# A change to a kernel

A Trainium2 kernel in raw Bass. Each change is traced through the code before it is run; then its result is given, and at the end why.

## The inputs

From the reference program:

~~~python
D_MODEL = 2048
BATCH = 1
SEQ = 256
DEPTH = 2
GRID_W = 64
CTX_LEN = 256
HEAD_DIM = 128
Q_BLOCK = 128
ROPE_BASE = 10000.0
EPS = 1e-6
NEG_INF = -1e30
A_HEADS = 8
A_QK_DIM = 64
A_V_DIM = 128
B_HEADS = 8
B_KV_HEADS = 2
WINDOW = 128
NBAND = (WINDOW + Q_BLOCK - 1) // Q_BLOCK
PAD = NBAND * Q_BLOCK
BAND = (2 * NBAND + 1) * Q_BLOCK
C_HEADS = 8
C_KV_HEADS = 2
D_HEADS = 8
D_Q_RANK = 512
D_KV_RANK = 256
D_NOPE = 128
D_ROPE = 64
D_V = 128
A_Q = A_HEADS * 2 * A_QK_DIM
A_K = A_HEADS * 2 * A_QK_DIM
A_V = A_HEADS * A_V_DIM
A_IN = A_Q + A_K + A_V
B_Q = B_HEADS * HEAD_DIM
B_K = B_KV_HEADS * HEAD_DIM
B_V = B_KV_HEADS * HEAD_DIM
B_IN = B_Q + B_K + B_V
C_Q = C_HEADS * HEAD_DIM
C_K = C_KV_HEADS * HEAD_DIM
C_V = C_KV_HEADS * HEAD_DIM
C_IN = C_Q + C_K + C_V
D_IN = D_Q_RANK + D_KV_RANK + D_ROPE
MIX_WIDTH = A_HEADS * A_V_DIM + B_HEADS * HEAD_DIM
EVEN_IN = A_IN + B_IN + MIX_WIDTH
ODD_IN = C_IN + D_IN + MIX_WIDTH
N_EVEN = (DEPTH + 1) // 2
N_ODD = DEPTH // 2
def setup_inputs(seed=0):
    out = dict(first_inputs(seed))
    for name, value in second_inputs(seed + 1).items():
        if name != "x":
            out[name + "_2"] = value
    return out
def setup_inputs(seed=0):
    import zlib
    import numpy as np
    out = dict(_drawn_inputs(seed))
    spreads = {}
    factors = {'b_mod': 8.0,
     'norm_g': 8.0,
     'final_g': 2.796,
     'a_lam_q1': 8.0,
     'a_lam_k1': 3.128,
     'a_lam_q2': 200.0,
     'a_lam_k2': 3.507,
     'a_sub_g': 8.0,
     'b_sink': 8.0,
     'c_q_g': 8.0,
     'c_k_g': 8.0,
     'd_q_a_g': 8.0,
     'd_kv_a_g': 8.0,
     'd_w_q_b': 4.572,
     'norm_g_2': 3.874,
     'b_mod_2': 3.98,
     'na_rpb_2': 200.0,
     'pool_scale_2': 15.185,
     'rw_w2_2': 8.0,
     'rw_a0_2': 2.677,
     'rw_k_k_2': 158.101,
     'rw_k_a_2': 4.757,
     'rw_lnx_g_2': 64.0,
     'rw_lnx_b_2': 200.0}
    for name, (base, spread) in spreads.items():
        noise = np.random.default_rng([zlib.crc32(name.encode()), seed]).standard_normal(out[name].shape)
        drawn = base * np.exp(spread * noise) if base else spread * noise
        out[name] = jnp.asarray(drawn.astype(out[name].dtype))
    for name, factor in factors.items():
        out[name] = (out[name] * factor).astype(out[name].dtype)
    return out
~~~

## The kernel

This version passes the check below. Parts that the changes do not touch are left out, as marked.

~~~python
import numpy as np
import concourse.bass as bass
from concourse import mybir
from concourse.alu_op_type import AluOpType as ALU
from contextlib import ExitStack
P = 128
D = 2048
KT = D // P
NL = 256
NC = 256
T = NC + NL
COLS = 256
EPS = 1e-6
LNX_EPS = 64e-5
GRID = 64
# ... lines 16 to 18 left out
def rope_tables(dim):
# ... lines 20 to 23 left out
    col = (pos % GRID).astype(np.float32)
    ang = np.concatenate([inv[:, None] * row[None], inv[:, None] * col[None]], 0).astype(np.float32)
# ... lines 26 to 54 left out
        before = (i[:, None] < i[None, :CH]) if d == 0 else (i[:, None] > i[None, :CH])
# ... lines 56 to 69 left out
def resets():
    m = np.ones((P, T), np.float32)
    m[:, ::CH] = 0.0
    return m
def panels(w, cols=None):
    w = np.asarray(w)
    if cols is not None:
        w = w[:, cols]
# ... lines 78 to 86 left out
def lay_out(i):
# ... lines 88 to 91 left out
    a["ng"] = tiled(np.stack([i["norm_g"][0], i["norm_g"][1], i["norm_g_2"][0], i["final_g"], i["final_g_2"]]))
# ... lines 93 to 126 left out
    a["c_mat"] = np.stack([np.eye(P, dtype=np.float32), np.ones((P, P), np.float32), block_ones(64)], 1)
# ... lines 128 to 138 left out
        self.sem, self.n = sem, 0
# ... lines 140 to 147 left out
class Fast:
    def __init__(self, f, kind, j, landed, low, top, sums, b, t, banks, cols, dst, work, same, sums_used, n_sum):
# ... lines 150 to 152 left out
        self.banks, self.cols, self.dst, self.work = banks, cols, dst, work
# ... lines 154 to 159 left out
class Norm:
    def __init__(self, tiles, n, cols, out, g, sq, r, banks):
        self.tiles, self.n, self.cols, self.out, self.g = tiles, n, cols, out, g
        self.sq, self.r, self.banks = sq, r, banks
def spread(counts, n):
    total, ends, done, at = sum(counts), [0] * n, 0, 0
# ... lines 166 to 172 left out
def build(nc, A, out):
# ... lines 174 to 177 left out
    with ctx:
        def sb(name, shape):
            return ctx.enter_context(nc.sbuf_tensor(name, shape, f32))
        def sem(name):
            return ctx.enter_context(nc.semaphore(name))
        spill = nc.dram_tensor("x_aside", (P, KT, NL), f32, kind="Internal").ap()
        xl = sb("x_latent", [P, KT, NL])
        xc = sb("x_context", [P, KT, NC])
# ... lines 186 to 189 left out
        ident, ones, head_ones = (mats[:, n, :] for n in range(3))
# ... lines 191 to 193 left out
        gain2 = sb("gain2", [P, KT])
# ... lines 195 to 199 left out
        ng = sb("ng", [P, KT, 5])
# ... lines 201 to 209 left out
        ps = ctx.enter_context(nc.psum_tensor("ps", [P, 8, 512], f32))
# ... lines 211 to 217 left out
        WK = 13440
# ... lines 219 to 224 left out
        lsq = z(WK, 2, 512)
        lacc = z(WK + 1024, 512)
        lr = z(WK + 1536, 512)
        lr2 = z(WK + 2048, 512)
# ... lines 229 to 235 left out
        xlf = xl[:, :, :].rearrange("p a t -> p (a t)")
# ... lines 237 to 245 left out
        s_pass = sem("s_pass")
        s_evac = [sem("s_evac0"), sem("s_evac1")]
        s_mrows = sem("s_mrows")
        s_mrow = sem("s_mrow")
        s_mcol = sem("s_mcol")
        s_mod = sem("s_mod")
        s_lsq = sem("s_lsq")
        s_lsu = sem("s_lsu")
        s_lacc = sem("s_lacc")
        s_lsum = sem("s_lsum")
# ... lines 256 to 261 stand in the diff
        s_dve = sem("s_dve")
        s_cexp = sem("s_cexp")
        s_cond = sem("s_cond")
        s_sq = sem("s_sq")
        s_sqused = sem("s_sqused")
        s_ms = sem("s_ms")
        s_rms = sem("s_rms")
        s_normed = sem("s_normed")
        s_rot = sem("s_rot")
        s_roped = sem("s_roped")
        s_sc = sem("s_sc")
# ... lines 273 to 455 left out
        for at, (name, j) in enumerate(ring):
# ... lines 457 to 524 left out
        for hd in range(8):
            for q in range(4):
                nk = NC if q < 2 else T
# ... lines 528 to 532 left out
        for hd in range(8):
            for q in range(4):
                nk = NC if q < 2 else T
# ... lines 536 to 541 left out
        for hd in range(8):
            for q in range(2):
                cols = slice(q * P, (q + 1) * P)
                g = hd // 4
                unit("c", nk=T, scale=P ** -0.5, out=y256[:, hd, cols], sets=[[(q_c[:, hd, cols], k_c[:, g, :])]],
                     v=[v_c[:, t, g * P:(g + 1) * P] for t in range(4)])
                unit("d", nk=T, scale=192 ** -0.5, out=y256[:, 8 + hd, cols],
                     sets=[[(qn[:, hd, cols], kn[:, hd, :]), (qp[:, hd // 2, cols], kpeh[:, hd % 2, :])]],
                     v=[v_d[:, t, hd * P:(hd + 1) * P] for t in range(4)])
        for pair in range(8):
            for q, hd in ((0, 2 * pair), (0, 2 * pair + 1), (1, 2 * pair), (1, 2 * pair + 1)):
                cols, r = slice(q * P, (q + 1) * P), 64 * (hd % 2)
                unit("n", nk=T, scale=64 ** -0.5, out=y256[r:r + 64, hd // 2, cols], dv=64, vrow=r,
                     pair_out=y256[:, hd // 2, cols],
                     bias=rpb[:, 2 - 2 * q:6 - 2 * q, hd, :], mask="bias",
                     sets=[[(q_n[r:r + 64, hd // 2, cols], k_n[r:r + 64, hd // 2, :])]],
# ... lines 558 to 576 left out
        def head_units(tiles, gs, sq, r, banks):
            return [Norm(tiles=[t], n=P, cols=T, out=[t], g=[g], sq=sq, r=r, banks=banks) for t, g in zip(tiles, gs)]
# ... lines 579 to 584 left out
        norm("d1", [Norm(tiles=[cq[:, t, :] for t in range(4)], n=512, cols=NL, out=[cq[:, t, :] for t in range(4)],
                         g=[dg[:, t:t + 1] for t in range(4)], sq=z(6656, 4, 512), r=z(8704, 2, 512), banks=(5,))])
        norm("d2", [Norm(tiles=[ckv[:, t, :] for t in range(2)], n=256, cols=T, out=[ckv[:, t, :] for t in range(2)],
# ... lines 588 to 598 left out
        def pair_view(t, n):
            return t[:, n, :].rearrange("p (a t) -> p a t", t=T)[:, :, NC:T]
        rope_units("a", [pair_view(qk_a, n) for n in range(8)], 64)
        rope_units("b", [pair_view(q_b, n) for n in range(4)] + [pair_view(k_b, 0)], 128)
        rope_units("c", [q_c[:, 2 * n:2 * n + 2, :] for n in range(4)] + [k_c[:, :, NC:T]], 128)
        rope_units("dk", [kpe[:, :, NC:T]], 64)
# ... lines 605 to 649 left out
        def half_rows(hf):
            return slice(64 * hf, 64 * hf + 64)
# ... lines 652 to 660 left out
        late_t = [h[:, 2 * n:2 * n + 2, 0:NC] for n in range(3)]
# ... lines 662 to 667 left out
        lsq3, lacc3, lr3 = z(15296, 2, NL), z(15808, NL), z(16064, NL)
        def quarters(x, hk):
            return x[:, 0:hk, 0:P], x[:, 0:hk, P:NL], x[:, hk:2 * hk, 0:P], x[:, hk:2 * hk, P:NL]
        h_parts = quarters(h[:, :, NC:T], 8)
        h_sums = h[:, 0:8, 0:P], h[:, 0:8, P:NC], h[:, 8:16, P:NC], h[:, 8:16, 0:P]
        y_parts = [quarters(y256[:, 8 * b:8 * b + 8, :], 4) for b in range(3)]
        y_sums = []
        for b, at in enumerate((0, 10240, 15296)):
# ... lines 676 to 692 left out
        def add_fast(kind, j, landed, low, top, sums, b, t, banks, cols, dst, work, same, sums_used, pool=False):
            n_sum[0] += 0 if pool else 1
            fasts.append(Fast(len(fasts), kind, j, landed, low, top, sums, b, t, banks, cols, dst, work, same, sums_used,
# ... lines 696 to 771 left out
        def _(sp):
# ... lines 773 to 798 left out
            sp.dma_start(xl[:, :, :], A["x"]).then_inc(s_x0l, 16)
# ... lines 800 to 813 left out
            for n in fetch_order:
                slot, after, src, cols = loads[n]
# ... lines 816 to 822 left out
                for half in range(2):
                    sp.dma_start(fast_slots[slot][:, half * cols:half * cols + cols], src[:, half * cols:half * cols + cols])\
                        .then_inc(s_gw[slot], 16)
            for n in range(4):
                sp.wait_ge(s_out, 4 * (n + 1))
                sp.dma_start(out[:, 4 * n:4 * n + 4, :], xl[:, 4 * n:4 * n + 4, :]).then_inc(s_end, 16)
            sp.wait_ge(s_end, 16 * 4)
        @block.gpsimd
        def _(pool):
            loads = [(cond, A["cond"], s_first), (sel, A["c_sel"], s_small), (bmod, A["bmod"], s_small), (ng, A["ng"], s_small),
                     (mats[:, 0:3, :], A["c_mat"], s_small), (rope, A["c_rope"], s_const),
                     (hg, A["hg"], s_const), (dg, A["dg"], s_const), (rwp, A["rwp"], s_const)]
            for dst, src, landed in loads:
                pool.dma_start(dst[tuple(slice(None) for _ in dst.shape)], src).then_inc(landed, 16)
            pool.dma_start(sink[:, :], A["sink"].broadcast_to([P, 8])).then_inc(s_const, 16)
            pool.dma_start(lamv[:, :, :], A["lam"].rearrange("(o a) b -> o a b", o=1).broadcast_to([P, 4, 64]))\
# ... lines 839 to 844 left out
            pool.dma_start(xl[:, :, :], A["x"]).then_inc(s_x, 16)
# ... lines 846 to 851 left out
            pool.dma_start(spill, xl[:, :, :]).then_inc(s_spill, 16)
# ... lines 853 to 866 left out
            for it in range(8):
# ... lines 868 to 872 left out
                for n in range(20):
                    if n >= 8:
                        pool.wait_ge(s_pp, 20 * it + n - 7)
                    tt(am[:, n % 8, :, :, :], dsb[:, :, n % 4, :, :],
                       lvm[:, n // 4:n // 4 + 1, :].rearrange("p (a b) t -> p a b t", a=1).broadcast_to([P, 2, 2, CH]),
# ... lines 878 to 885 left out
                for d in range(2):
                    tt(fas[:, d, :].rearrange("p (c t) -> p c t", t=CH), far[:, d, 0, :].rearrange("p (c t) -> p c t", t=CH),
                       dprev[:, d, :].rearrange("p (c o) -> p c o", o=1).broadcast_to([P, 8, CH]), ALU.mult)
                for d in range(2):
                    last = tt(frs[:, d, :].rearrange("p (c t) -> p c t", t=CH),
                              far[:, d, 1, NC:T].rearrange("p (c t) -> p c t", t=CH),
                              dprev[:, d, 4:8].rearrange("p (c o) -> p c o", o=1).broadcast_to([P, 4, CH]), ALU.mult)
# ... lines 893 to 904 left out
            pool.dma_start(xl[:, :, :], spill).then_inc(s_x2, 16)
        CONST = 16 * 6
        @block.tensor
        def _(pe):
# ... lines 909 to 938 left out
            def mod_cols(m):
# ... lines 940 to 942 left out
                for n in range(2):
                    last = nc.tensor.transpose(ps[:, col_bank(m), COLS + n * P:COLS + (n + 1) * P],
                                               mrow[:, m % 2, n * P:(n + 1) * P], ident)
                last.then_inc(s_mcol, 1)
            def sources(s, j):
                if s.src is None:
                    return [h[:, k, (0 if s.kind in ("cm", "tm") else NC):T] for k in range(KT)]
# ... lines 950 to 1011 left out
            def head_sum(name, n):
# ... lines 1013 to 1015 left out
                for k in range(len(u.tiles)):
                    pe.wait_ge(s_sq, q + k + 1)
                    mm(ps[:, norm_bank(u, i), 0:u.cols], ones, u.sq[:, (q + k) % u.sq.shape[1], 0:u.cols], start=(k == 0),
                       stop=(k == len(u.tiles) - 1)).then_inc(s_sqused, 1)
            def attend(name, beside, also=lambda i: None):
# ... lines 1021 to 1023 left out
                for i in range(n + 3):
# ... lines 1025 to 1031 left out
                    elif i < n:
# ... lines 1033 to 1038 left out
                        for si, ops in enumerate(u.sets):
                            bank = 2 + si if len(u.sets) == 2 else 2 + g % 2
                            for k, (a, b) in enumerate(ops):
                                last = mm(ps[:, bank, 0:u.nk], a, b, start=(k == 0), stop=(k == len(ops) - 1))
# ... lines 1043 to 1045 left out
                    if 2 <= i <= n + 1:
# ... lines 1047 to 1050 left out
                        for t in range(u.nk // P):
                            last = nc.tensor.transpose(ps[:, 4, t * P:(t + 1) * P], e_b[:, g % 2, 0, t * P:(t + 1) * P], ident)
# ... lines 1053 to 1078 left out
            def rw_passes(it, xs):
                for x in xs:
# ... lines 1081 to 1090 left out
                    for k in range(KT):
                        halves.wait(m, k)
                        last = mm(to, halves.rows(k)[:, m * P:(m + 1) * P], h[:, k, NC * n:T],
# ... lines 1094 to 1099 left out
            def late_passes(panels, each):
                for c in panels:
# ... lines 1102 to 1108 left out
                    for n in range(2):
                        for k in range(KT):
                            halves.wait(n, k)
                            last = mm(ps[:, LATE_BANK[c], n * NL:(n + 1) * NL], halves.rows(k)[:, n * P:(n + 1) * P], h[:, k, NC:T],
# ... lines 1113 to 1142 left out
            def rw_blocks(it):
                for x in range(2):
                    for tok in range(4):
                        for d in range(2):
                            for hf in range(2):
                                for hd in range(2):
                                    c = slice(tok * P + 64 * hf, tok * P + 64 * hf + 64)
# ... lines 1150 to 1153 left out
            def rw_transpose(it, q):
                src = kvs[:, 1, :] if q == 0 else fbk[:, (q - 1) % 2, (q - 1) // 2, :]
                for t in range(4):
                    last = nc.tensor.transpose(ps[:, 7, t * P:(t + 1) * P], src[:, t * P:(t + 1) * P], ident)
                last.then_inc(s_tr, 1)
            def rw_keys(it, hd):
                for tok in range(4):
                    for d in range(2):
                        for hf in range(2):
                            c = slice(tok * P + 64 * hf, tok * P + 64 * hf + 64)
# ... lines 1164 to 1167 left out
            def rw_reads(it, hd):
                for x in range(2):
                    for tok in range(2):
                        for d in range(2):
                            for hf in range(2):
                                c = slice(NC + tok * P + 64 * hf, NC + tok * P + 64 * hf + 64)
# ... lines 1174 to 1178 left out
            def turn(it, n):
# ... lines 1180 to 1185 left out
                for hd in range(2):
                    last = nc.tensor.transpose(ps[:, 7, hd * P:(hd + 1) * P],
                                               xx[:, 0, n % 4, hd, :, :].rearrange("p d t -> p (d t)"), ident)
# ... lines 1189 to 1255 left out
            def rw_own(i, last_start):
                for d, (tok, hf) in enumerate(steps(i)):
                    r = half_rows(hf)
                    for hd in range(2):
                        last = mm(ps[r, 7, 64 * hd:64 * hd + 64], mak[r, tok, hd, d, :], btk[r, 0, tok, half_rows(hd)],
                                  start=(hd == 0), stop=last_start, skip_group_check=True)
                return last
            def rw_out_state(i, d, first):
                tok, hf = steps(i)[d]
                c0 = (tok - 2) * P + 64 * hf
                for hd in range(2):
                    mm(ps[half_rows(hd), 4, c0:c0 + 64], state[:, d, half_rows(hd)], frs[:, d, c0:c0 + 64],
                       start=first, stop=False, skip_group_check=True)
            def rw_out_own(i, d):
                tok, hf = steps(i)[d]
                c0, r = (tok - 2) * P + 64 * hf, half_rows(hf)
                for hd in range(2):
                    mm(ps[half_rows(hd), 4, c0:c0 + 64], us_[r, half_rows(hd)], mr[r, 0, tok - 2, hd, d, :],
                       start=False, stop=False, skip_group_check=True)
                    last = mm(ps[half_rows(hd), 4, c0:c0 + 64], btk[r, 0, tok, half_rows(hd)], mr[r, 1, tok - 2, hd, d, :],
                              start=False, stop=True, skip_group_check=True)
                return last
            def rw_recur(it, passes=iter(()), feed=None):
# ... lines 1279 to 1284 left out
                for d in range(2):
                    mm(ps[:, 5 + d, 0:P], ident, zeros, start=True, stop=True)
                for i in range(8):
                    ds = steps(i)
                    if i >= 1:
# ... lines 1290 to 1292 left out
                        for d, (tok, hf) in enumerate(ds):
                            last = mm(ps[half_rows(hf), 7, 0:P], fas[:, d, tok * P + 64 * hf:tok * P + 64 * hf + 64],
                                      state[:, d, :], start=False, stop=True, skip_group_check=True)
# ... lines 1296 to 1337 left out
            def product(F, n):
                f = F.f
                (a11, a12, _, a22), (s1, s2, s3, s4), (b11, _, b21, b22), (t1, t2, t3, t4) = F.a, F.s, F.b, F.t
                left, right, bank = ((a11, b11, 0), (s2, t2, 1), (s3, t3, 2), (s1, t1, 3), (a12, b21, 0), (a22, t4, 2),
# ... lines 1342 to 1378 left out
                for tb in range(2 if F.kind in ("a_v", "n_v") else 1):
                    for k in range(F.hk):
                        if F.kind in ("a_v", "n_v"):
                            c = slice(tb * P, tb * P + P)
                            last = mm(ps[:, F.banks[bank], c], right[:, k, c], left[:, k, :], start=(n < 4 and tb == 0 and k == 0),
                                      stop=(k == F.hk - 1), skip_group_check=True)
                        else:
                            last = mm(ps[:, F.banks[bank], 0:F.cols], left[:, k, :], right[:, k, :], start=(n < 4 and k == 0),
                                      stop=(k == F.hk - 1), skip_group_check=True)
                        if n == 4 and tb == 0 and k == 0 and f < merge_from:
                            last.then_inc(s_half[ring_slot[place[F.kind, F.j]]], 1)
                last.then_inc(s_prod, 1)
            def fast_panel(name, j, between=lambda n: None):
                F = by_panel[name, j]
                for n in range(7):
                    product(F, n)
                    if n == 0 and mod_before(name, j) is not None:
                        mod_cols(mod_before(name, j))
                    between(n)
                if mod_after(name, j) is not None and (name, j) != ("wo0", 7):
                    mod_rows(mod_after(name, j))
# ... lines 1400 to 1405 stand in the diff
                        pe.wait_ge(s_wlow[b], 16)
                        pe.wait_ge(s_wtop[b], 16)
                pe.wait_ge(s_hc, k + 1)
                pe.wait_ge(s_hl, k + 1)
                for c in cs:
                    rows = (low_slots if k < 8 else top_slots)[7 + c // 2][:, k % 8 * COLS + c % 2 * P:k % 8 * COLS + c % 2 * P + P]
                    last = mm(ps[:, c, :], rows, h[:, k, :], start=(k == 0), stop=(k == KT - 1))
                    if k == KT - 1:
                        last.then_inc(s_front, 1)
            pe.wait_ge(s_cond, 1)
# ... lines 1416 to 1418 left out
            for e in range(2):
                for n in range(2):
                    last = mm(ps[:, 4 + e, 0:NL], ones, facc[e][:, n * NL:(n + 1) * NL], start=(n == 0), stop=(n == 1))
# ... lines 1422 to 1455 left out
            pe.wait_ge(s_bias, 16)
            attend("b", beside("b"), lambda i: head_sum("a", 7) if i == 1 else None)
            run(project("gate0", [4]))
            evacuated(passes_to("gate0"))
            for j in range(5, 8):
                fast_panel("gate0", j)
            quarters_taken(by_panel["gate0", 7])
            run(project("wo0", [0], gates="gate0"))
            evacuated(passes_to("wo0"))
            for j in range(1, 8):
# ... lines 1466 to 1475 stand in the diff
                if n >= 1:
                    head_sum("c1", n - 1)
            run(value)
            pe.wait_ge(s_hc, 2 * KT)
            value = project("c_k")
            run(value, 8)
            head_sum("c1", 3)
            run(value)
            value = project("c_v")
            run(value, 8)
# ... lines 1486 to 1498 left out
            evacuated(passes_to("d_v"))
            pe.wait_ge(s_roped, rope_base["dq"] + 2)
            pe.wait_ge(s_kpe, 2)
            attend("d", beside("d"))
            run(project("gate1", range(4, 8)))
            value = project("wo1", gates="gate1")
            run(value, KT)
            pe.wait_ge(s_lacc, 14 + 7)
            for n in range(2):
                last = mm(ps[:, 5, 0:NL], ones, lacc2[:, n * NL:(n + 1) * NL], start=(n == 0), stop=(n == 1))
# ... lines 1509 to 1518 stand in the diff
            for j in range(4):
                fast_panel("n_k", j)
            for j in range(N_FAST):
                fast_panel("n_v", j)
            quarters_taken(by_panel["n_v", N_FAST - 1])
            run(project("n_v", range(N_FAST, 4)))
            evacuated(passes_to("n_v"))
            attend("n", beside("n"))
            def pooled(n):
                g = n % 4
# ... lines 1529 to 1562 left out
                rw_recur(it, rw_passes(it + 2, (0, 1)) if it < 6 else late_passes([[0, 1], [3, 4]][it - 6], 2),
                         it + 1 if it < 7 else None)
            rw_mean(7)
            pe.wait_ge(s_lgate, 4)
            product(fasts[merge_from], 0)
            rw_variance(7)
            pe.wait_ge(s_lgate, 5)
            for n in range(1, 7):
                product(fasts[merge_from], n)
            pe.wait_ge(s_yc, 16)
            for F in fasts[merge_from + 1:]:
# ... lines 1574 to 1582 stand in the diff
            def mod_copy(m):
                act.wait_ge(s_mrows, m + 1)
                if m >= 2:
                    act.wait_ge(s_mcol, m - 1)
                f(mrow[:, m % 2, :], ps[:, 7, 0:COLS], ACT.Copy).then_inc(s_mrow, 1)
            def take(name, js=None):
                s = segs[name]
                for j in js if js is not None else range(s.n):
                    for n in range(s.nt):
                        q = pass_no[name, j, n]
                        act.wait_ge(s_pass, q + 1)
# ... lines 1594 to 1611 left out
            def residual_squares(name, sums, parts, js=range(8)):
                s = segs[name]
                for t in range(2 * js[0], 2 * js[-1] + 2):
# ... lines 1615 to 1617 left out
                    if t == 0 and sums[1] > 0:
                        act.wait_ge(s_lsum, sums[1])
                    if t >= 3:
                        act.wait_ge(s_lacc, sums[0] + t - 2)
                    for c, (x, scaled) in enumerate(parts):
                        o = (lacc if t == 0 else lsq[:, t % 2, :])[:, c * NL:(c + 1) * NL]
                        if scaled:
                            last = f(o, x[:, t, :], ACT.Square, scale=ng[:, t, 3:4])
# ... lines 1626 to 1631 left out
            def layer_root(n, c0, c1, r=lr):
                act.wait_ge(s_lms, n)
                f(r[:, c0:c1], r[:, c0:c1], ACT.Sqrt).then_inc(s_lrt, 1)
            def shift(l, t, who, e):
                act.wait_ge(s_hs, e + 1)
                v = h[:, t, 0:NC] if who == 1 else h[:, t, NC:T]
                f(v, v, ACT.Identity, bias=modc[:, l, t, who:who + 1]).then_inc(s_hc if who == 1 else s_hl, 1)
# ... lines 1639 to 1657 left out
            def square(name, n):
                u, q = norms[name][n], norm_sq[name][n]
                depth = u.sq.shape[1]
                for k, t in enumerate(u.tiles):
                    if q + k >= depth:
                        act.wait_ge(s_sqused, q + k - depth + 1)
                    f(u.sq[:, (q + k) % depth, 0:u.cols], t, ACT.Square).then_inc(s_sq, 1)
            def root(name, n):
                u, i = norms[name][n], norm_base[name][n]
                r = u.r[:, i % 2, 0:u.cols]
                act.wait_ge(s_ms, i + 1)
                f(r, r, ACT.Sqrt).then_inc(s_rms, 1)
            def attend(name, beside, also=lambda i: None):
# ... lines 1671 to 1673 left out
                for i in range(n + 3):
# ... lines 1675 to 1677 left out
                    if i < n:
# ... lines 1679 to 1682 left out
                        for si in range(len(u.sets)):
                            bank = 2 + si if len(u.sets) == 2 else 2 + g % 2
                            src = ms_b[:, g % 2, 0:u.nk] if u.mask is not None else ps[:, bank, 0:u.nk]
# ... lines 1686 to 1726 left out
            def rw_decays(it, d):
# ... lines 1728 to 1732 left out
                f(far[:, d, 1, NC:T], incl[:, NC:T], ACT.Exp, scale=-DECAY)
# ... lines 1734 to 1801 left out
            def keep_first(F):
# ... lines 1803 to 1805 left out
                f(F.work[0], ps[:, F.banks[0], 0:F.cols], ACT.Copy).then_inc(s_m1, 1)
            def part(F, n):
                v = ps[:, F.banks[n], 0:F.cols]
# ... lines 1809 to 1834 left out
            def first_squares(j):
                for t in (2 * j, 2 * j + 1):
# ... lines 1837 to 1839 left out
                    f(lsq[:, t % 2, 0:NC], xc[:, t, :], ACT.Square)
                    f(lsq[:, t % 2, NC:T], xl[:, t, :], ACT.Square).then_inc(s_lsq, 1)
# ... lines 1842 to 1854 left out
            for m in range(16):
                for p in FIRST_TILES.get(m - 1, ()):
                    for t in (2 * p, 2 * p + 1):
                        for who in (1, 0):
                            shift(0, t, who, e)
                            e += 1
                mod_copy(m)
                if m == 0:
                    layer_root(1, 0, 512)
            for p in FIRST_TILES[15]:
                for t in (2 * p, 2 * p + 1):
                    for who in (1, 0):
                        shift(0, t, who, e)
# ... lines 1868 to 1914 left out
                act.wait_ge(s_c11, F.f + 1)
                f(gate_t, gate_c, ACT.Tanh, scale=0.5).then_inc(s_gtanh, 1)
            run(residual_squares("wo0", (0, 0), [(xc, False), (xl, False)], [0]))
            f(warm[:, :], sel[:, 0:1], ACT.Sqrt)
            for j in range(1, 8):
                F = by_panel["wo0", j]
                keep_first(F)
                if j >= 2:
                    first_squares(j - 1)
                first_quarter(F)
# ... lines 1925 to 1931 stand in the diff
                    e += 1
                if who == 0:
                    copy_after("wo0", 7)
            def query_square(n):
                b, q = pass_no["c_q", n, 1] % 2, pass_no["c_q", n, 1]
                act.wait_ge(s_evac[b], q // 2 + 1)
                act.wait_ge(s_evac[1 - b], (q - 1) // 2 + 1)
                square("c1", n)
            value = take("c_q")
            for n in range(4):
# ... lines 1942 to 1994 left out
            for n in range(8):
                next(value)
                if n >= 3:
                    act.wait_ge(s_lacc, 14 + n - 2)
                f(lacc2 if n == 0 else lsq2[:, n % 2, :], xcf[:, 512 * n:512 * (n + 1)], ACT.Square).then_inc(s_lsq, 1)
            run(value)
            for t, _ in enumerate(residual_squares("wo1", (14 + 7, 2), [(xl, False), (xl, True)])):
                if t == 0:
                    layer_root(3, 0, NL, lrc)
                if 2 <= t <= 9:
# ... lines 2005 to 2012 stand in the diff
            copy_after("wo1", 7)
            run(take("n_q"))
            for name, js in (("n_k", range(4)), ("n_v", range(N_FAST))):
                for j in js:
                    keep_first(by_panel[name, j])
                    first_quarter(by_panel[name, j])
                    copy_after(name, j)
            run(take("n_v", range(N_FAST, 4)))
            attend("n", beside("n", take))
            run(gate_tanh("gate_n", range(3)))
# ... lines 2023 to 2041 left out
            def squares(j):
                for t in (2 * j, 2 * j + 1):
# ... lines 2044 to 2046 left out
                    f(lacc3 if t == 0 else lsq3[:, t % 2, :], xl[:, t, :], ACT.Square).then_inc(s_lsq, 1)
# ... lines 2048 to 2051 left out
                if j >= 1:
                    keep_first(by_panel["mg", j])
                first_quarter(by_panel["mg", j])
                other_quarters(by_panel["mg", j])
                keep_first(by_panel["br", j])
                first_quarter(by_panel["br", j])
            for j in range(8):
                keep_first(by_panel["out", j])
                if j == 0:
                    f(warm[:, :], sel[:, 0:1], ACT.Sqrt)
                if j >= 1:
# ... lines 2063 to 2069 stand in the diff
            done = Count(s_dve)
            def link(ins):
                ins.then_inc(done.sem, 1)
                done.n += 1
                dve.wait_ge(done.sem, done.n)
            def mod_add(m):
                l, panel = mod_panel(m)
                dve.wait_ge(s_mcol, m + 1)
                out = modc[:, l, 2 * panel:2 * panel + 2, :]
                groups = ps[:, col_bank(m), COLS:2 * COLS].rearrange("p (a g t) -> p a t g", a=2, g=4)
                link(v_.reduce_sum(out, groups[:, :, 0:2, :], X))
                v_.tensor_tensor(out, out, bmod[:, 2 * panel:2 * panel + 2, l:l + 1].broadcast_to([P, 2, 2]), ALU.add)\
                    .then_inc(s_mod, 1)
                if 8 <= panel < 16:
                    t = 2 * (panel - 8)
                    dve.wait_ge(s_mod, m + 1)
                    link(v_.scalar_tensor_tensor(gain[:, t:t + 2, :], modc[:, l, KT + t:KT + t + 2, :], 1.0,
                                                 ng[:, t:t + 2, l:l + 1].broadcast_to([P, 2, 2]), ALU.add, ALU.mult))
# ... lines 2088 to 2099 left out
            def h_tile(l, t, who, r):
                x, v = (xc, h[:, t, 0:NC]) if who == 1 else (xl, h[:, t, NC:T])
                v_.scalar_tensor_tensor(v, x[:, t, :], gain[:, t, who:who + 1], r, ALU.mult, ALU.mult).then_inc(s_hs, 1)
            def head_mean(name, n):
# ... lines 2104 to 2107 left out
                v_.tensor_scalar(u.r[:, i % 2, 0:u.cols], ps[:, norm_bank(u, i), 0:u.cols], 1.0 / u.n, EPS, ALU.mult, ALU.add)\
                    .then_inc(s_ms, 1)
            def head_scale(name, n):
                u, i = norms[name][n], norm_base[name][n]
                r = u.r[:, i % 2, 0:u.cols]
                dve.wait_ge(s_rms, i + 1)
                link(v_.reciprocal(r, r))
# ... lines 2115 to 2117 left out
            def rope_apply(name, n):
# ... lines 2119 to 2122 left out
                cos = rope[:, c:c + 1, :].broadcast_to([P, a, NL])
                sin = rope[:, c + 1:c + 2, :].broadcast_to([P, a, NL])
# ... lines 2125 to 2129 left out
            def attend(name, beside, also=lambda i: None):
# ... lines 2131 to 2133 left out
                for i in range(n + 3):
                    if i < n:
                        u, g = us[i], u0 + i
                        s = st[:, g % 2, :]
                        bank = 2 + g % 2
# ... lines 2139 to 2141 left out
                        if u.mask is not None:
                            m = ms_b[:, g % 2, :]
                            link(v_.tensor_scalar(m[:, 0:NC], ps[:, bank, 0:NC], u.scale, None, ALU.mult))
                            if u.mask == "bias":
                                mask = u.bias
                                mv = m[:, NC:T].rearrange("p (a b) -> p a b", b=64)
                                pv = ps[:, bank, NC:T].rearrange("p (a b) -> p a b", b=64)
                            else:
                                mask, mv, pv = u.mask, m[:, NC:T], ps[:, bank, NC:T]
# ... lines 2151 to 2160 left out
                        else:
                            link(v_.reduce_max(s[:, 0:1], ps[:, bank, 0:u.nk], X))
# ... lines 2163 to 2167 left out
                    if 1 <= i <= n:
# ... lines 2169 to 2173 left out
                        link(v_.reciprocal(s[:, 8:8 + k], s[:, 4:4 + k]))
# ... lines 2175 to 2216 left out
            def residual(name, l, sums, parts, js=range(8)):
                s = segs[name]
                for t in range(2 * js[0], 2 * js[-1] + 2):
# ... lines 2220 to 2222 left out
                    for x, c, who in parts:
                        last = v_.scalar_tensor_tensor(x[:, t, :], ps[:, q % 2, c:c + NL], modc[:, l, 2 * KT + t, who:who + 1],
# ... lines 2225 to 2228 left out
                    if t >= 2:
# ... lines 2230 to 2232 left out
                        cols = sums[2]
                        v_.tensor_tensor(lacc[:, 0:cols], lacc[:, 0:cols], lsq[:, (t - 1) % 2, 0:cols], ALU.add)\
                            .then_inc(s_lacc, 1)
                    yield
            def layer_mean(n, src, cols, r=lr):
                dve.wait_ge(s_lsum, n)
                v_.tensor_scalar(r[:, 0:cols], src, 1.0 / D, EPS, ALU.mult, ALU.add).then_inc(s_lms, 1)
# ... lines 2240 to 2254 left out
            def rw_features(it):
# ... lines 2256 to 2265 left out
                v_.reciprocal(sqt[:, 0:256], sqt[:, 0:256])
                yield
                link(v_.reciprocal(sqt[:, 256:512], sqt[:, 256:512]))
# ... lines 2269 to 2271 left out
                for d in range(2):
# ... lines 2273 to 2286 left out
                    else:
                        sv = sqt.rearrange("p (c t) -> p c t", t=CH)
                        link(v_.tensor_tensor(xfac[:, 0, :].rearrange("p (c t) -> p c t", t=CH),
                                              sv[:, :, CH - 1:CH].broadcast_to([P, 8, CH]), sv, ALU.subtract))
# ... lines 2291 to 2298 left out
                    if d == 0:
                        v_.tensor_copy(ksum, kd[:, NC:T])
                    else:
                        v_.tensor_tensor(ksum, ksum, kd[:, NC:T], ALU.add)
# ... lines 2303 to 2307 left out
                    last = v_.tensor_tensor(far[:, d, 1, NC:T], far[:, d, 1, NC:T], rs, ALU.mult)
# ... lines 2309 to 2314 left out
                v_.tensor_tensor(bonus[it % 2], ps[:, 2, 0:NL], kvs[:, 1, NC:T], ALU.mult).then_inc(s_bon, 1)
# ... lines 2316 to 2329 left out
            def rw_readout(it):
                dve.wait_ge(s_nrm2, it + 1)
                link(v_.reciprocal(yq, yq))
# ... lines 2333 to 2336 left out
            def rw_invert(it):
# ... lines 2338 to 2341 left out
                def reads(hd):
                    dve.wait_ge(s_rr, 2 * it + 2 - hd)
                    v_.tensor_tensor(mr[:, :, :, hd, :, :].rearrange("p x k d t -> p (x k) d t"),
                                     ps[:, 2 if hd else 1, :].rearrange("p (k d t) -> p k d t", d=2, t=64),
                                     chunkm[:, :, 1, :].rearrange("p (o d) t -> p o d t", o=1).broadcast_to([P, 4, 2, 64]),
# ... lines 2347 to 2350 left out
                for hd in range(2):
                    last = v_.tensor_tensor(xx[:, 0, :, hd, :, :].rearrange("p k d t -> p k (d t)"),
                                            ps[:, 5 + hd, :].rearrange("p (k t) -> p k t", t=2 * CH),
                                            lv0.rearrange("p (o t) -> p o t", o=1).broadcast_to([P, 4, 2 * CH]), ALU.mult)
                link(last)
                for tok in range(4):
                    v = xx[:, 0, tok, :, :, :].rearrange("p h d t -> p (h d) t")
                    v_.tensor_tensor(v, v, eye64.rearrange("p (o t) -> p o t", o=1).broadcast_to([P, 4, CH]), ALU.add)\
# ... lines 2359 to 2367 left out
                for hd in range(2):
                    dve.wait_ge(s_ak, 2 * it + hd + 1)
                    v_.tensor_tensor(mak[:, :, hd, :, :], ps[:, 2 if hd else 1, :].rearrange("p (k d t) -> p k d t", d=2, t=64),
                                     chunkm[:, :, 0, :].rearrange("p (o d) t -> p o d t", o=1).broadcast_to([P, 4, 2, 64]),
# ... lines 2372 to 2413 left out
            def tee(b, t, rows=slice(None), done=None):
# ... lines 2415 to 2443 left out
            def part(F, n):
                return tiled_part(F, ps[:, F.banks[n], 0:F.cols])
            def common(F):
# ... lines 2447 to 2451 left out
                link(v_.tensor_tensor(a, ps[:, F.banks[1], 0:F.cols], m, ALU.add))
                dve.wait_ge(s_prod, 7 * F.f + 3)
                v_.tensor_tensor(b, ps[:, F.banks[2], 0:F.cols], a, ALU.add).then_inc(s_u3, 1)
# ... lines 2455 to 2491 left out
            link(v_.reciprocal(condt[:, :, :], condt[:, :, :]))
# ... lines 2493 to 2503 left out
            v_.tensor_scalar(lr[:, 0:NL], ps[:, 4, 0:NL], 1.0 / D, EPS, ALU.mult, ALU.add)
            v_.tensor_scalar(lr[:, NL:T], ps[:, 5, 0:NL], 1.0 / D, EPS, ALU.mult, ALU.add).then_inc(s_lms, 1)
            for m in range(16):
                mod_add(m)
                if m == 0:
                    dve.wait_ge(s_lrt, 1)
                    link(v_.reciprocal(lr, lr))
                for p in FIRST_TILES.get(m, ()):
                    for t in (2 * p, 2 * p + 1):
                        h_tile(0, t, 1, lr[:, 0:NL])
                        h_tile(0, t, 0, lr[:, NL:T])
# ... lines 2515 to 2562 left out
            run(residual("wo0", 0, (16, 0, T), [(xc, 0, 1), (xl, NC, 0)], [0]))
            for j in range(1, 8):
                F = by_panel["wo0", j]
                fast_panel(F, by_panel["wo0", j + 1] if j < 7 else None)
                dve.wait_ge(s_c11, F.f + 1)
                dve.wait_ge(s_c12, F.f + 1)
                for t in (2 * j, 2 * j + 1):
                    for x, c, who in ((xc, 0, 1), (xl, NC, 0)):
                        at = (t % 2) * T + c
                        last = v_.scalar_tensor_tensor(x[:, t, :], wo_c[:, at:at + NL], modc[:, 0, 2 * KT + t, who:who + 1],
                                                       x[:, t, :], ALU.mult, ALU.add)
                    last.then_inc(s_xr, 1)
                for t in (2 * j, 2 * j + 1):
                    dve.wait_ge(s_lsq, 16 + t)
# ... lines 2577 to 2588 stand in the diff
                if n < 3:
                    head_mean("c1", n + 1)
                head_scale("c1", n)
            run(adds("c_k"))
            for n in range(2):
                head_mean("c2", n)
            for n in range(2):
                head_scale("c2", n)
            for r in (0, 1):
                rope_apply("c", r)
            run(adds("c_v"))
# ... lines 2600 to 2627 left out
                if n >= 1:
                    v_.tensor_tensor(lacc2, lacc2, lsq2[:, n % 2, :], ALU.add).then_inc(s_lacc, 1)
            run(value)
            for t, _ in enumerate(residual("wo1", 1, (40, 14 + 7, T), [(xl, 0, 0)])):
                if t == 0:
                    layer_mean(2, ps[:, 5, 0:NL], NL, lrc)
                if t == 7:
                    link(v_.tensor_tensor(gain2[:, :], gain[:, :, 0], ng[:, :, 3], ALU.mult))
                if t == 1:
                    dve.wait_ge(s_lrt, 3)
                    link(v_.reciprocal(lrc, lrc))
# ... lines 2639 to 2657 stand in the diff
            run(tee(h0_parts, h0_sums, done=s_th))
            n_first = by_panel["n_k", 0].f
            run(sums(fasts[n_first]))
            for f in range(n_first, merge_from):
                fast_panel(fasts[f], fasts[f + 1] if f < merge_from - 1 else None)
            run(adds("n_v", range(N_FAST, 4)))
            dve.wait_ge(s_bias, 16 * 3)
            bv = rpb.rearrange("p a b c -> p (a b) c")
            link(v_.tensor_tensor(bv, bv, cmask.rearrange("p (o c) -> p o c", o=1).broadcast_to([P, 96, GRID]), ALU.add))
            attend("n", beside("n", adds))
            dve.wait_ge(s_mod, 72)
            link(v_.tensor_scalar(modc[:, 2, 2 * KT:, :], modc[:, 2, 2 * KT:, :], 0.5, None, ALU.mult))
            def pooled(n):
# ... lines 2671 to 2675 left out
                else:
                    scale = rwp[:, 2 * g:2 * g + 2, 0:1].broadcast_to([P, 2, NL])
# ... lines 2678 to 2719 left out
            late = tee(m_parts, m_sums, rows=slice(6, 8), done=s_tm)
            mgs, brs, outs = ([by_panel[kind, j] for j in range(n)] for kind, n in (("mg", 24), ("br", 24), ("out", 8)))
            for j in range(24):
# ... lines 2723 to 2740 left out
                if j == 23:
                    dve.wait_ge(s_md, 21)
                    run(tee(m_parts, m_sums, rows=slice(0, 6)))
# ... lines 2744 to 2752 left out
            for j in range(8):
# ... lines 2754 to 2761 left out
                third(F)
                second(F)
                dve.wait_ge(s_c11, F.f + 1)
                dve.wait_ge(s_c12, F.f + 1)
                for t in (2 * j, 2 * j + 1):
                    v_.scalar_tensor_tensor(xl[:, t, :], cb[:, j % 2, (t % 2) * NL:(t % 2 + 1) * NL],
                                            modc[:, 2, 2 * KT + t, 0:1], xl[:, t, :], ALU.mult, ALU.add).then_inc(s_xr, 1)
                for t in (2 * j, 2 * j + 1):
                    if t >= 2:
                        dve.wait_ge(s_lsq, 56 + t)
# ... lines 2772 to 2782 stand in the diff
    from concourse.bass_utils import run_bass_kernel_spmd
    arrays = lay_out({k: np.asarray(v) for k, v in inputs.items()})
    nc = bacc.Bacc("TRN2", target_bir_lowering=False, num_devices=1)
    aps = {k: nc.dram_tensor(f"in_{k}", v.shape, mybir.dt.float32, kind="ExternalInput").ap() for k, v in arrays.items()}
    out = nc.dram_tensor("out", (P, KT, NL), mybir.dt.float32, kind="ExternalOutput").ap()
    build(nc, aps, out)
    r = run_bass_kernel_spmd(nc, [{f"in_{k}": v for k, v in arrays.items()}], core_ids=[0])
    got = r.results[0]["out"]
    return np.ascontiguousarray(got.transpose(1, 0, 2).reshape(D, NL).T)[None]
~~~

## The check

Each version is built for the chip and then run in the instruction-level simulator with its race detector on. The run must end, and the outputs must be finite and agree with the reference within bounds. A version can fail by a data race, a semaphore race, a deadlock, NaN or inf, wrong values, a read of memory that it has not written, or a refusal by the build. The simulator fills memory that was never written with NaN and refuses most reads of bytes that still belong to an earlier tile.

## Change 1, to the kernel above

~~~diff
--- before.py
+++ after.py
@@ -256,6 +256,8 @@
         s_lms = sem("s_lms")
         s_lrt = sem("s_lrt")
         s_hs = sem("s_hs")
+        s_lrec = sem("s_lrec")
+        s_lbc = sem("s_lbc")
         s_x1 = sem("s_x1")
         s_rwp = sem("s_rwp")
         s_rwe = sem("s_rwe")
@@ -1400,6 +1402,15 @@
             def quarters_taken(F):
                 pe.wait_ge(s_c11, F.f + 1)
                 pe.wait_ge(s_c12, F.f + 1)
+            def token_sums(bank, n, squares, start, stop):
+                for c in range(n):
+                    last = mm(ps[:, bank, c:c + 1], squares[:, c * P:(c + 1) * P], ones[:, 0:1], start=start and c == 0, stop=stop,
+                              skip_group_check=True)
+                return last
+            def spread_roots(bank, cols):
+                for at, col in cols:
+                    last = mm(ps[:, bank, at:at + P], col.broadcast_to([P, P]), ident, start=True, stop=True)
+                last.then_inc(s_lbc, 1)
             def front_tile(k, cs=range(4)):
                 if k == 0:
                     for b in (7, 8):
@@ -1466,10 +1477,13 @@
                 fast_panel("wo0", j)
             quarters_taken(by_panel["wo0", 7])
             pe.wait_ge(s_lacc, 14)
-            mm(ps[:, 4, :], ones, lacc, start=True, stop=False)
+            token_sums(4, 4, lacc, True, False)
             pe.wait_ge(s_lsq, 32)
-            mm(ps[:, 4, :], ones, lsq[:, 1, :], start=False, stop=True).then_inc(s_lsum, 1)
+            token_sums(4, 4, lsq[:, 1, :], False, True).then_inc(s_lsum, 1)
             mod_rows(mod_after("wo0", 7))
+            pe.wait_ge(s_lrec, 1)
+            spread_roots(6, [((n - 2) * P, lr[:, n:n + 1]) for n in (2, 3)])
+            spread_roots(5, [(n * P, lr[:, n:n + 1]) for n in (0, 1)])
             value = project("c_q", layer=1)
             for n in range(4):
                 run(value, 32)
@@ -1509,10 +1523,13 @@
             last.then_inc(s_lsum, 1)
             run(value)
             pe.wait_ge(s_lacc, 14 + 7 + 14)
-            mm(ps[:, 4, :], ones, lacc, start=True, stop=False)
+            token_sums(4, 4, lacc, True, False)
             pe.wait_ge(s_lsq, 56)
-            mm(ps[:, 4, :], ones, lsq[:, 1, :], start=False, stop=True).then_inc(s_lsum, 1)
+            token_sums(4, 4, lsq[:, 1, :], False, True).then_inc(s_lsum, 1)
             mod_rows(mod_after("wo1", 7))
+            pe.wait_ge(s_lrec, 2)
+            spread_roots(6, [(n * P, lr2[:, n:n + 1]) for n in range(2)])
+            spread_roots(5, [(n * P, lr[:, n:n + 1]) for n in range(2)])
             run(project("n_q", layer=2))
             pe.wait_ge(s_hc, 3 * KT)
             evacuated(passes_to("n_q"))
@@ -1574,9 +1591,11 @@
                 for n in range(7):
                     product(F, n)
             pe.wait_ge(s_lacc, 14 + 7 + 14 + 14)
-            mm(ps[:, 4, 0:NL], ones, lacc3, start=True, stop=False)
+            token_sums(4, 2, lacc3, True, False)
             pe.wait_ge(s_lsq, 72)
-            mm(ps[:, 4, 0:NL], ones, lsq3[:, 1, :], start=False, stop=True).then_inc(s_lsum, 1)
+            token_sums(4, 2, lsq3[:, 1, :], False, True).then_inc(s_lsum, 1)
+            pe.wait_ge(s_lrec, 3)
+            spread_roots(5, [(n * P, lr3[:, n:n + 1]) for n in range(2)])
         @block.scalar
         def _(act):
             f = nc.scalar.activation
@@ -1925,7 +1944,7 @@
                 if j < 7:
                     copy_after("wo0", j)
             first_squares(7)
-            layer_root(2, 0, 512)
+            layer_root(2, 0, 4)
             for who in (0, 1):
                 for t in range(KT):
                     shift(1, t, who, e)
@@ -2005,8 +2024,8 @@
                     for tile in (2 * t - 4, 2 * t - 3):
                         shift(2, tile, 1, e)
                         e += 1
-            layer_root(5, 0, NL, lr2)
-            layer_root(5, 0, NL)
+            layer_root(5, 0, 2, lr2)
+            layer_root(5, 0, 2)
             for t in range(KT):
                 shift(2, t, 0, e)
                 e += 1
@@ -2063,7 +2082,7 @@
                     squares(j - 1)
                 first_quarter(by_panel["out", j])
             squares(7)
-            layer_root(6, 0, NL, lr3)
+            layer_root(6, 0, 2, lr3)
         @block.vector
         def _(dve):
             v_ = nc.vector
@@ -2577,12 +2596,13 @@
                     if t >= 3:
                         dve.wait_ge(s_lacc, t - 2)
                     v_.tensor_tensor(lacc, lacc, lsq[:, (t - 1) % 2, :], ALU.add).then_inc(s_lacc, 1)
-            layer_mean(1, ps[:, 4, :], T)
+            layer_mean(1, ps[:, 4, 0:4], 4)
             dve.wait_ge(s_lrt, 2)
-            for who, cols in ((0, slice(NL, T)), (1, slice(0, NL))):
-                link(v_.reciprocal(lr[:, cols], lr[:, cols]))
+            v_.reciprocal(lr[:, 0:4], lr[:, 0:4]).then_inc(s_lrec, 1)
+            for who in (0, 1):
+                dve.wait_ge(s_lbc, 1 + who)
                 for t in range(KT):
-                    h_tile(1, t, who, lr[:, cols])
+                    h_tile(1, t, who, ps[:, 6 - who, 0:NL])
             run(adds("c_q"))
             head_mean("c1", 0)
             for n in range(4):
@@ -2639,19 +2659,22 @@
                 if 2 <= t <= 9:
                     for tile in (2 * t - 4, 2 * t - 3):
                         h_tile(2, tile, 1, lrc)
-            layer_mean(3, ps[:, 4, 0:NL], NL)
-            link(v_.tensor_scalar(lr2[:, 0:NL], ps[:, 4, NL:T], 1.0 / D, None, ALU.mult))
-            v_.scalar_tensor_tensor(lr2[:, 0:NL], lr[:, 0:NL], EPS, lr2[:, 0:NL], ALU.mult, ALU.add).then_inc(s_lms, 1)
+            layer_mean(3, ps[:, 4, 0:2], 2)
+            link(v_.tensor_scalar(lr2[:, 0:2], ps[:, 4, 2:4], 1.0 / D, None, ALU.mult))
+            dve.wait_ge(s_lms, 4)
+            v_.scalar_tensor_tensor(lr2[:, 0:2], lr[:, 0:2], EPS, lr2[:, 0:2], ALU.mult, ALU.add).then_inc(s_lms, 1)
             dve.wait_ge(s_lrt, 4)
-            link(v_.reciprocal(lr2[:, 0:NL], lr2[:, 0:NL]))
+            v_.reciprocal(lr2[:, 0:2], lr2[:, 0:2])
+            dve.wait_ge(s_lrt, 5)
+            v_.reciprocal(lr[:, 0:2], lr[:, 0:2]).then_inc(s_lrec, 1)
+            dve.wait_ge(s_lbc, 3)
             for t in range(KT):
-                v_.scalar_tensor_tensor(h[:, t, NC:T], xl[:, t, :], gain2[:, t:t + 1], lr2[:, 0:NL], ALU.mult, ALU.mult)\
+                v_.scalar_tensor_tensor(h[:, t, NC:T], xl[:, t, :], gain2[:, t:t + 1], ps[:, 6, 0:NL], ALU.mult, ALU.mult)\
                     .then_inc(s_hs, 1)
             mod_add(mod_before("n_q", 0))
-            dve.wait_ge(s_lrt, 5)
-            link(v_.reciprocal(lr[:, 0:NL], lr[:, 0:NL]))
+            dve.wait_ge(s_lbc, 4)
             for t in range(KT):
-                last = v_.scalar_tensor_tensor(xl[:, t, :], xl[:, t, :], ng[:, t, 3:4], lr[:, 0:NL], ALU.mult, ALU.mult)
+                last = v_.scalar_tensor_tensor(xl[:, t, :], xl[:, t, :], ng[:, t, 3:4], ps[:, 5, 0:NL], ALU.mult, ALU.mult)
             last.then_inc(s_x1, 1)
             dve.wait_ge(s_hc, 3 * KT)
             dve.wait_ge(s_hl, 3 * KT)
@@ -2772,11 +2795,12 @@
                         if t >= 3:
                             dve.wait_ge(s_lacc, 14 + 7 + 14 + t - 2)
                         v_.tensor_tensor(lacc3, lacc3, lsq3[:, (t - 1) % 2, :], ALU.add).then_inc(s_lacc, 1)
-            layer_mean(4, ps[:, 4, 0:NL], NL, lr3)
+            layer_mean(4, ps[:, 4, 0:2], 2, lr3)
             dve.wait_ge(s_lrt, 6)
-            link(v_.reciprocal(lr3, lr3))
+            v_.reciprocal(lr3[:, 0:2], lr3[:, 0:2]).then_inc(s_lrec, 1)
+            dve.wait_ge(s_lbc, 5)
             for t in range(KT):
-                v_.scalar_tensor_tensor(xl[:, t, :], xl[:, t, :], ng[:, t, 4:5], lr3, ALU.mult, ALU.mult)\
+                v_.scalar_tensor_tensor(xl[:, t, :], xl[:, t, :], ng[:, t, 4:5], ps[:, 5, 0:NL], ALU.mult, ALU.mult)\
                     .then_inc(s_out, 1)
 def kernel(**inputs):
     import concourse.bacc as bacc
~~~

### Trace

**Step 1. The hunks in order.**
- Two semaphores, `s_lrec` and `s_lbc`, are added.
- PE gains `token_sums` (one-column matmuls) and `spread_roots` (a broadcast column against `ident`).
- After wo0, the bank 4 sums become columns 0:4. PE waits `s_lrec` 1, then writes bank 6 and bank 5, columns 0:256.
- After wo1, the same with `s_lrec` 2, from `lr2` and `lr`.
- At the end, bank 4 columns 0:2, `s_lrec` 3, bank 5.
- ACT roots shrink to 4, 2, 2 and 2 columns.
- DVE means and reciprocals shrink, and the scaling reads PSUM banks 6 and 5 after `s_lbc` 1 to 5.

**Step 2. Shapes of `token_sums`.** The stationary operand is `squares[:, c*P:(c+1)*P]`, [128, 128], and the moving operand is `ones[:, 0:1]`, [128, 1]. The output is [128, 1]: partition p gets the sum over features for token c·128+p. For wo0, c = 0..3 covers 512 tokens. For wo1, columns 0 and 1 are plain squares and 2 and 3 the scaled ones, matching `ps[:, 4, 0:2]` and `ps[:, 4, 2:4]`. `lacc3` has 256 columns, so n = 2 fits.

**Step 3. Does one `start` serve four columns?** In the first call only c = 0 carries `start`. The Trainium skill's PSUM page says such a matmul clears the written-bits of the whole 2 KiB bank in the quadrants written, so columns 1..3 find clear bits and overwrite. The second call has `start=False`, finds every bit set and adds. No start falls between, and `mod_rows` comes after the second call. The sums are right.

**Step 4. Shapes of `spread_roots`.** out[m, n] = sum over k of col[k]·ident[k, n] = col[n], for every m. Each row thus holds 128 token factors, as `h_tile` needs. The second `start=True` in the bank clears bits, not data, and nothing accumulates. The stationary operand has step 0 along the free dimension, with partitions in dim 0; both operands are fp32 in SBUF, and 128 columns fit one bank.

**Step 5. Which tokens go where?** wo0: bank 6 gets n = 2, 3 at offsets 0 and 128, the latent half; bank 5 gets n = 0, 1, the context. DVE reads `ps[:, 6 - who, 0:NL]`: who = 0 takes bank 6, who = 1 takes bank 5. That agrees with `h_tile`, where who = 1 is `xc`. wo1: bank 6 from `lr2` feeds `h`, bank 5 from `lr` feeds `xl`. The final call uses bank 5 for both token tiles.

**Step 6. Semaphore values.** `s_lbc` rises once per call: 1, 2 (wo0), 3, 4 (wo1), 5. DVE waits 1+who, then 3, 4, 5. `s_lrec` goes 1, 2, 3 against PE waits 1, 2, 3. `s_lms` goes 1 (front), 2, 3 (`lrc`), 4, 5, 6; ACT waits 1, 2, 3, 5, 5, 6. `s_lrt` goes 1..6, with DVE waits 1, 2, 3, 4, 5, 6. Each has one incrementing engine in the printed lines.

**Step 7. The `lr`/`lr2` sequence in wo1.** `layer_mean(3, ...)` writes `lr[:, 0:2]`. The next instruction writes `lr2` and is linked. The third reads both; `dve.wait_ge(s_lms, 4)` covers the first and the link the second. ACT overwrites `lr` only after `s_lms` 5, so EPS multiplies mean+EPS before the root. Is `lr2`'s reciprocal finished when PE reads it? It carries no increment, but the later reciprocal of `lr` does. DVE is a strict FIFO, with a pipeline drain between operations, so the later completion covers it. PE's wait on `s_lrec` 2 orders both.

**Step 8. Are banks 5 and 6 free when PE writes them?** `s_lrec` 1 follows all of DVE's wo0 work in queue order, and through `s_lrt` 2 all of ACT's, `first_squares(7)` included. The quarter reads of panel 7 are therefore over whichever banks they used. `s_lrec` 2 and 3 do the same for wo1 and out. PE's bank 5 write overlaps DVE's bank 6 reads, which are different banks.

**Step 9. What PE writes next while DVE reads.** `project("c_q")` uses pass banks `q % 2`, 0 and 1. `head_sum("c1", ...)` may use another bank, but it waits `s_sq`. ACT squares only after its 32 shifts, and every shift waits `s_hs`, so all 32 DVE reads are over. `mod_rows` and `mod_copy` use bank 7.

**Step 10. Can `mod_cols` strike a bank being read?** It needs `s_mrow`, and `copy_after("wo0", 7)` follows the who = 0 shifts, so the bank 6 reads are over by then. Bank 5 reads may still run. `col_bank` is left out; a value of 5 would collide, 6 or 7 would not. In wo1 the column write for `n_q` 0 comes after the latent shifts, hence after bank 6. DVE waits for it in `mod_add` before starting on bank 5. No printed line makes it bank 5.

**Step 11. n_k after n_q.** DVE's 16 `xl` operations read bank 5 while PE runs `n_q` on banks 0 and 1. `n_k` products that use sums need `tee(h0_parts, ...)`, later on DVE's queue. Product 0 takes raw quarters into `F.banks[0]`; its waits and bank are left out. The exposure exists only if that bank is 5 and nothing waits.

**Step 12. Deadlock.** In wo0, PE needs `s_lrec` 1, which needs DVE and ACT through `s_lsum`, incremented earlier on PE. DVE then needs `s_lbc`, sent before `c_q`. In wo1, DVE's `mod_add` needs `mod_cols`, inside `n_q`, which needs `h`, already produced from `s_lbc` 3. Both `s_lbc` 3 and 4 precede `n_q`. No cycle shows.

**Step 13. Operand legality and reuse.** Each scaling has one SBUF tensor, one PSUM tensor and an SBUF output, within the one-PSUM-input rule. PE's first reads of `lr` finish before `s_lbc` 2, long before `layer_mean(3, ...)` rewrites it. No unwritten column is read: roots and reciprocals span exactly the columns spread.

**Step 14. Weighing.** No fault is established. The riskiest access is DVE's read of bank 5 beside later PE writes. The shifts' `act.wait_ge(s_hs, e + 1)` closes it for head sums, and `s_lrec` closes the entry. `col_bank` and the first `n_k` bank stay unseen. The forecast is a pass, with a PSUM race as the main alternative.

Verdict before the run: it passes the check (chance of passing: 79 in 100).

### Result

The version passed the check. It also gave the right result on a Trainium2 chip.

## Why change 1 passed

A near version failed with a data race:

~~~text
PsumBankConflict: PSUM bank conflict (core 0): DVE READ(ps) and the earlier PE WRITE(ps) both use PSUM bank 6, partitions 0-31, and nothing orders them: the earlier instruction is PE instruction #3130 and engine DVE is only synchronized with PE instructions through #3128.
Prior Instruction I-5316 :  PE Matmult out=[dt.float32@ps_set+3200:[[4096, 128], [1, 128]]] in=[dt.float32@mats_set:[[640, 128], [1, 128]], dt.float32@zone_set+14977:[[17536, 128], [0, 128]]] start_tensor_calc=True stop_tensor_calc=True tile_size=(128, 128) tile_position=(0, 0)  update:S[s_lbc]++1
[cut]
~~~

From that version to this one:

~~~diff
--- before.py
+++ after.py
@@ -1483,6 +1483,6 @@
             mod_rows(mod_after("wo0", 7))
             pe.wait_ge(s_lrec, 1)
-            spread_roots(6, [(n * P, lr[:, n:n + 1]) for n in (2, 3)])
-            spread_roots(6, [(n * P, lr[:, n:n + 1]) for n in (0, 1)])
+            spread_roots(6, [((n - 2) * P, lr[:, n:n + 1]) for n in (2, 3)])
+            spread_roots(5, [(n * P, lr[:, n:n + 1]) for n in (0, 1)])
             value = project("c_q", layer=1)
             for n in range(4):
@@ -1530,5 +1530,5 @@
             pe.wait_ge(s_lrec, 2)
             spread_roots(6, [(n * P, lr2[:, n:n + 1]) for n in range(2)])
-            spread_roots(6, [(NL + n * P, lr[:, n:n + 1]) for n in range(2)])
+            spread_roots(5, [(n * P, lr[:, n:n + 1]) for n in range(2)])
             run(project("n_q", layer=2))
             pe.wait_ge(s_hc, 3 * KT)
@@ -2600,8 +2600,8 @@
             dve.wait_ge(s_lrt, 2)
             v_.reciprocal(lr[:, 0:4], lr[:, 0:4]).then_inc(s_lrec, 1)
-            for who, cols in ((0, slice(NL, T)), (1, slice(0, NL))):
+            for who in (0, 1):
                 dve.wait_ge(s_lbc, 1 + who)
                 for t in range(KT):
-                    h_tile(1, t, who, ps[:, 6, cols])
+                    h_tile(1, t, who, ps[:, 6 - who, 0:NL])
             run(adds("c_q"))
             head_mean("c1", 0)
@@ -2675,5 +2675,5 @@
             dve.wait_ge(s_lbc, 4)
             for t in range(KT):
-                last = v_.scalar_tensor_tensor(xl[:, t, :], xl[:, t, :], ng[:, t, 3:4], ps[:, 6, NL:T], ALU.mult, ALU.mult)
+                last = v_.scalar_tensor_tensor(xl[:, t, :], xl[:, t, :], ng[:, t, 3:4], ps[:, 5, 0:NL], ALU.mult, ALU.mult)
             last.then_inc(s_x1, 1)
             dve.wait_ge(s_hc, 3 * KT)
~~~

The place that could most easily break is the overlap of PE's second broadcast with DVE's first batch of reads. `dve.wait_ge(s_lbc, 1 + who)` with who = 0 releases DVE after the first `spread_roots`, while PE goes straight on to the second. `spread_roots(5, ...)` beside reads of `ps[:, 6 - who, 0:NL]` keeps them in different banks.

The near version kept both in bank 6. The message's output offset 3200 is 6·512+128. Its moving operand aside, the stationary column at 14977 is `lr` column 1, since 13440+1536 = 14976, and the matmul increments `s_lbc`. That is the last matmul of the wo0 call `(n * P, lr[:, n:n + 1]) for n in (0, 1)`. DVE was ordered only through #3128, two matmuls before #3130. The reader is most likely the who = 0 `h_tile` on columns 256:512, because the message does not print the DVE instruction.

The rule comes from the message and the Trainium skill's PSUM page: two engines conflict on one bank and quadrant even at disjoint columns. After wo1 the old code had the same shape, with `s_lbc` 3 releasing reads of bank 6 while `NL + n * P` was written there; the message does not name that pair, and bank 5 removes it too. The near version on a chip: not run.

The trace in hindsight. The forecast was right. Step 8 decided it: "PE's bank 5 write overlaps DVE's bank 6 reads, which are different banks" is exactly what the near version lacked. Steps 5 and 6 support it with the right bank map and `s_lbc` values 1 to 5. Steps 10 and 11 rested on left-out lines, the value of `col_bank` and the first `n_k` bank; the passing check reports no conflict there in its run. Step 14 named later PE writes to bank 5 as the riskiest access, rather than the overlap that step 8 had closed.

To carry over. When factors move from SBUF into PSUM in two batches with a semaphore each, check that the bank written by the second batch is not the one the first semaphore lets another engine read; disjoint columns do not separate them.
